# A change to a kernel

A Trainium2 kernel in raw Bass. Each change is traced through the code before it is run; then its result is given, and at the end why.

## The inputs

From the reference program:

~~~python
D_MODEL = 2048
BATCH = 1
SEQ = 256
DEPTH = 1
CHUNK = 64
EPS = 1e-6
S5_GROUPS = 32
S5_GROUP_DIM = 16
S5_WIDTH = S5_GROUPS * S5_GROUP_DIM
S5_STATE = 64
S5_DT_MIN = 1e-3
S5_DT_MAX = 1e-1
HG_HEADS = 6
HG_DK = 128
HG_DV = 128
HG_KEY_WIDTH = HG_HEADS * HG_DK
HG_WIDTH = HG_HEADS * HG_DV
ML_HEADS = 4
ML_DH = 192
ML_WIDTH = ML_HEADS * ML_DH
ML_CONV = 4
MIX_WIDTH = S5_WIDTH + HG_WIDTH + ML_WIDTH
N_BRANCH = 3
FFN_DIM = 5632
FFN_CONV = 3
IN_WIDTHS = (S5_WIDTH,
             HG_KEY_WIDTH, HG_KEY_WIDTH,
             HG_WIDTH, HG_WIDTH,
             ML_WIDTH, ML_WIDTH, ML_WIDTH,
             ML_HEADS, ML_HEADS,
             N_BRANCH * D_MODEL)
IN_TOTAL = 12040
_first_inputs = first_inputs
_narrow_inputs = first_inputs
MLA_HEADS = 8
Q_LORA = 512
KV_LORA = 512
QK_NOPE = 128
QK_ROPE = 64
V_DIM = 128
ROPE_THETA = 10000.0
Q_BLOCK = 128
DIL_HEADS = 8
DIL_DIM = 128
DIL_PATTERNS = ((128, 1), (512, 4), (2048, 16))
DIL_BLOCK = 64
N_BRANCH_2 = 2
def setup_inputs(seed=0):
    out = dict(first_inputs(seed))
    for name, value in second_inputs(seed + 1).items():
        if name != "x":
            out[name + "_2"] = value
    return out
def setup_inputs(seed=0):
    import zlib
    import numpy as np
    out = dict(_drawn_inputs(seed))
    spreads = {}
    factors = {'g_mix_2': 8.0,
     'b_gate_2': 8.0,
     'g_cq_2': 8.0,
     'w_uq_2': 8.0,
     'g_ckv_2': 8.0,
     'w_ukv_2': 6.286,
     'g_q_nope_2': 8.0,
     'g_q_rope_2': 8.0,
     'g_k_nope_2': 8.0,
     'g_k_rope_2': 8.0,
     'g_q_dil_2': 64.0,
     'g_k_dil_2': 64.0,
     'w_o_mla_2': 6.285,
     'g_ffn_2': 29.765}
    for name, (base, spread) in spreads.items():
        noise = np.random.default_rng([zlib.crc32(name.encode()), seed]).standard_normal(out[name].shape)
        drawn = base * np.exp(spread * noise) if base else spread * noise
        out[name] = __import__('jax').numpy.asarray(drawn.astype(out[name].dtype))
    for name, factor in factors.items():
        out[name] = (out[name] * factor).astype(out[name].dtype)
    return out
~~~

## The kernel

This version passes the check below. Parts that the changes do not touch are left out, as marked.

~~~python
from contextlib import ExitStack
import numpy as np
import concourse.bass as bass
from concourse import mybir
F32 = mybir.dt.float32
R32 = mybir.dt.float32r
I32 = mybir.dt.int32
ALU = mybir.AluOpType
ACT = mybir.ActivationFunctionType
AX = mybir.AxisListType
P = 128
T = 256
TB = T // P
D = 2048
KT = D // P
EPS = 1e-6
RING = 4
UNIT = KT * P
# ... lines 19 to 33 left out
SPLIT_UP = 34
# ... lines 35 to 41 left out
PI_IN = 3.1415925
VEC = [("mix_norm", 16), ("final_norm", 16), ("ffn_norm", 16), ("g_mix", 16), ("g_ffn", 16),
       ("b_gate", 32), ("ffn_conv", 4 * 88), ("ml_conv", 5 * 6), ("s5_d", 4), ("b_glu", 4), ("hg_lb", 6),
       ("hg_norm", 6), ("ml_norm", 6), ("g_cq", 4), ("g_ckv", 4), ("g_q_nope", 1), ("g_k_nope", 1),
       ("g_q_rope", 2), ("g_k_rope", 2), ("g_q_dil", 1), ("g_k_dil", 1), ("lam_re", 16), ("lam_im", 16),
       ("log_dt", 16), ("b_ig", 1), ("b_fg", 1)]
VAT, _n = {}, 0
for _name, _w in VEC:
    VAT[_name] = _n
    _n += _w
VCOLS = _n
U0, CX0, F0, O0, Q0, OG0 = 0, 4, 10, 16, 22, 28
M_TILES = 34
PIECES = []
for _h in range(ML):
    _j = 3 * (_h // 2)
    PIECES.append([(_j, 0, 128, 0), (_j + 1, 0, 64, 128)] if _h % 2 == 0
                  else [(_j + 1, 64, 128, 0), (_j + 2, 0, 128, 64)])
HEAD_ORDER = [8, 9, 10, 0, 11, 1, 12, 2, 13, 3, 14, 4, 15, 5, 6, 7]
# ... lines 61 to 66 stand in the diff
    return (2, c - 2 * KT) if c >= 2 * KT else ((1 if c < 20 else 0), c - KT)
def gate_tile(c):
    for first, last, at in ((0, 20, 62), (20, 38, 28), (38, 46, 82), (46, 48, 90)):
        if first <= c < last:
            return at + c - first
GATE_TILE = {gate_of(c): gate_tile(c) for c in range(GATES)}
WHOLE2 = 3
SPLIT2 = IN2 + GATES2 + TOKENS2
class Count:
    def __init__(self, sem):
        self.sem, self.base, self.i, self.per, self.k = sem, 0, None, 0, 0
    def add(self, n=1):
        self.k += n
    def value(self):
        if self.i is None or self.per == 0:
            return self.base + self.k
        return self.i * self.per + (self.base + self.k)
    def enter(self, i, per):
        self.base, self.k, self.i, self.per = self.base + self.k, 0, i, per
# ... lines 86 to 88 left out
class Units:
    def __init__(self, landed, rounded, lowered, consumed, drained):
        self.pos = 0
        self.landed, self.rounded, self.lowered, self.consumed, self.drained = (
            [Count(s) for s in sems] for sems in (landed, rounded, lowered, consumed, drained))
    def next(self, drained=True, split=False):
        s = self.pos % RING
        self.pos += 1
        self.landed[s].add(16)
        before, free = self.consumed[s].value(), self.drained[s].value()
        self.consumed[s].add()
        if split:
            self.rounded[s].add()
            self.lowered[s].add()
        if drained:
            self.drained[s].add()
        return s, self.landed[s].value(), before, self.consumed[s].value(), free
# ... lines 106 to 111 left out
    def leave(self, n):
        self.pos += (n - 1) * self.turns * RING
        for c in self.landed + self.rounded + self.lowered + self.consumed + self.drained:
            c.leave(n)
    def skip(self, n, drained=True, split=False):
        for _ in range(n):
            self.next(drained, split)
    def align(self, slot):
        while self.pos % RING != slot:
            self.pos += 1
    def token_flags(self, odd):
        return [(q < 2) == odd for q in range(RING)]
    def token_banks(self, odd):
        return [(self.pos + q) % RING for q, kept in enumerate(self.token_flags(odd)) if kept]
    def skip_tokens(self, groups, first=False):
        for g in range(groups):
            for kept in self.token_flags((g % 2 == 1) != first):
                self.next(kept, True)
    def all_drained(self):
        return [(c.sem, c.value()) for c in self.drained]
def build(nc, t, out):
    with ExitStack() as ctx:
        def sb(name, shape, dt=F32):
            return ctx.enter_context(nc.sbuf_tensor(name, shape, dt))
        def alias(name, base, shape, at=0, more=0):
# ... lines 137 to 142 stand in the diff
        vec = sb("vec", [P, VCOLS])
        cst = sb("cst", [P, 3, P])
        pick = sb("pick", [P, 3, 2 * HEADS - 1])
        w_if = sb("w_if", [P, KT, 32 + ML])
        ones = sb("ones", [P, P])
        acol = sb("acol", [P, TB, ML])
        lb = sb("lb", [P, 4, HG])
        s5c = sb("s5c", [P, 16, S5_STATES])
        s5p = sb("s5p", [P, S5_STEPS, 2, S5_STATES])
        small = sb("small", [P, 2, 8])
        xms = sb("xms", [P, T])
        xrs = sb("xrs", [P, T])
        xtmp = sb("xtmp", [P, T])
        sb("arena_pad", [P, -nc.sbuf_base % 128 // 4])
        ARENA = nc.sbuf_bytes_remaining // 4 // 16 * 16
        arena = sb("arena", [P, ARENA])
        arena_base = nc.sbuf_base - ARENA * 4
        def tiles(at, n):
            assert at + n * T <= ARENA, (at + n * T, ARENA)
            return arena[:, at:at + n * T].rearrange("p (k t) -> p k t", t=T)
        w_low = alias("w_low", ring_base, [P, RING, UNIT])
        w_high = alias("w_high", arena_base, [P, RING, UNIT], 94, W_SHIFT)
        mix_high, mix_low = (alias(f"mix_{n}", arena_base, [P, KT, T], a) for n, a in (("high", 46), ("low", 62)))
        in2_early = alias("in2_early", hT_base, [P, 8, 2, T])
        in2_mid = alias("in2_mid", arena_base, [P, 3, 2, T], 88)
        in2_next = alias("in2_next", arena_base, [P, 1, 2, T], 127)
        in2_late = alias("in2_late", arena_base, [P, KT - LATE, 2, T], 0)
        in2 = [part[:, k] for part, n in ((in2_early, 8), (in2_mid, 3), (in2_next, 1), (in2_late, KT - LATE))
               for k in range(n)]
        in2_high, in2_low = [x[:, 0] for x in in2], [x[:, 1] for x in in2]
        out_both = alias("out_both", arena_base, [P, 2, KT, T], 46)
# ... lines 174 to 183 stand in the diff
        ups = [part[:, k] for part in (up_early, up_late) for k in range(8)]
        acts_both = alias("acts_both", arena_base, [P, 2, FF_TILES, T], 0)
        acts_low, acts_high = acts_both[:, 0], acts_both[:, 1]
        MT = tiles(0, M_TILES)
        VN = arena[:, 34 * T:46 * T].rearrange("p (b h c) -> p b h c", b=TB, c=P)
        W = 94 * T
        CONV, CA, QH, KH = tiles(78 * T, 6), MT[:, CX0:CX0 + 6], tiles(W + 6 * T, 6), tiles(W + 12 * T, 6)
        rows = arena[0:ML, W + 18 * T:W + 24 * T].rearrange("p (k t) -> p k t", t=T)
        MB, TH = tiles(W + 24 * T, 4), tiles(W + 28 * T, 4)
        PM = arena[:, W:W + 6 * T].rearrange("p (h c) -> p h c", h=ML)
        HH, MSQ = CA, QH
        HK, HPR, HX1 = tiles(W, 6), tiles(W + 6 * T, 6), tiles(W + 12 * T, 6)
        HX0, HF, HQ = MT[:, CX0:CX0 + 6], MT[:, F0:F0 + 6], MT[:, Q0:Q0 + 6]
        PD = tiles(W + 18 * T, 6)
        PO = arena[:, W + 24 * T:W + 27 * T].rearrange("p (h c) -> p h c", h=HG)
        hmask = arena[:, W + 33 * T:W + 37 * T].bitcast(I32).rearrange("p (l c) -> p l c", l=8)
        HO, HSQ = HX1, HX0
        SR, SI = tiles(W, 4), tiles(W + 4 * T, 4)
# ... lines 202 to 204 left out
        s5_b, s5_c = arena[:, 12 * T:16 * T], arena[:, W + 12 * T:W + 16 * T]
        c_re, c_im, c_new, c_tmp = (arena[:, a * T:(a + 2) * T].rearrange("p (n c) -> p n c", c=S5_ROWS)
                                    for a in (106, 108, 102, 104))
        powers = arena[:, 90 * T:94 * T].rearrange("p (j n a) -> p j n a", j=4, a=S5_SIDE)
        ACTS = tiles(0, FF_TILES)
        cv = tiles(127 * T, 4)
        sum2, square2 = arena[:, 129 * T:130 * T], arena[:, 130 * T:131 * T]
        final_rs, mix2_rs = arena[:, 42 * T:43 * T], arena[:, 43 * T:44 * T]
        in2_rs = arena[:, 44 * T:45 * T]
        P2 = tiles(8 * T, 26)
        VD = arena[:, 34 * T:42 * T].rearrange("p (b h c) -> p b h c", b=TB, c=P)
# ... lines 216 to 218 left out
        VM = arena[:, 86 * T:94 * T].rearrange("p (b h c) -> p b h c", b=TB, c=P)
# ... lines 220 to 228 left out
        bank = [ctx.enter_context(nc.psum_tensor(f"bank{i}", [P, 2, T], F32)) for i in range(4)]
# ... lines 230 to 232 left out
        def sem(name):
            return ctx.enter_context(nc.semaphore(name))
# ... lines 235 to 238 left out
        drained = [sem(f"bank_drained{s}") for s in range(RING)]
# ... lines 240 to 248 left out
        norm_mean, norm_rooted, norm_done = sem("norm_mean"), sem("norm_rooted"), sem("norm_done")
        norm_rows, norm_spread = sem("norm_rows_ready"), sem("norm_rows_spread")
        conv_ready, conv_act, qk_ready = sem("ml_conv_ready"), sem("ml_conv_act"), sem("ml_qk_ready")
        if_summed, rows_abs, rows_log, rows_ready, rows_thr = (sem("ml_if_summed"), sem("ml_rows_abs"),
                                                               sem("ml_rows_log"), sem("ml_rows_ready"),
                                                               sem("ml_rows_threshold"))
        cast_done, cast_taken = sem("ml_broadcast_done"), sem("ml_broadcast_taken")
        ml_scored, ml_arg, ml_exp, ml_p = sem("ml_scored"), sem("ml_arg"), sem("ml_exp"), sem("ml_p")
        ml_den_taken = sem("ml_den_taken")
        ml_den, ml_rden, ml_num, ml_h = sem("ml_den"), sem("ml_rden"), sem("ml_num"), sem("ml_h")
        ml_done = sem("ml_done")
        hg_x, hg_scored, hg_taken, hg_out, hg_kept = (sem("hg_x"), sem("hg_scored"), sem("hg_taken"),
                                                      sem("hg_out"), sem("hg_kept"))
        hg_done = sem("hg_done")
        lb_arg, lb_exp = sem("hg_bound_arg"), sem("hg_bound_exp")
        s5_arg, s5_fn = sem("s5_arg"), sem("s5_function")
        s5_fed, s5_in, s5_states = sem("s5_fed"), sem("s5_input_turned"), sem("s5_states")
        s5_c_made = sem("s5_output_matrix_made")
        s5_pre, s5_gelu = sem("s5_pre"), sem("s5_gelu")
# ... lines 268 to 273 stand in the diff
        half_consumed = [sem(f"half_consumed{s}") for s in range(RING)]
        silu_pair, ff_done, conv_made = sem("silu_pair"), sem("ff_act_done"), sem("ff_conv_made")
        half_copied = sem("ff_low_half_copied")
        x_normed, gains_made = sem("x_normalised"), sem("mix2_gains_made")
        raw_squared2, raw_summed2 = sem("raw_squared_with_gain"), sem("raw_squares_with_gain_summed")
        merged_rounded, merged_lowered = sem("merged_rounded"), sem("merged_lowered")
        y_rounded, y_lowered = sem("y_rounded"), sem("y_lowered")
        y2_rounded, y2_lowered = sem("y2_rounded"), sem("y2_lowered")
        raw_rounded, raw_lowered = sem("raw_rounded"), sem("raw_lowered")
        raw_squared, raw_summed = sem("raw_squared"), sem("raw_squares_summed")
        acts_rounded, acts_lowered = sem("acts_rounded"), sem("acts_lowered")
        last_acts_lowered = sem("last_acts_lowered")
        down_drained = [sem(f"down_drained{b}") for b in range(2)]
        at_scored, at_max, at_exp, at_p = sem("at_scored"), sem("at_max"), sem("at_exp"), sem("at_p")
        at_turned, at_pt, at_out, at_kept = sem("at_turned"), sem("at_pt"), sem("at_out"), sem("at_kept")
        at_bias = sem("at_bias")
        in2_made, gate2_summed, gate2_done = sem("in2_made"), sem("gate2_summed"), sem("gate2_done")
        key_turned = sem("key_rope_turned")
        block = ctx.enter_context(nc.Block())
# ... lines 293 to 332 left out
        def _(sp):
# ... lines 334 to 365 left out
            halves = Units(half_landed, half_rounded, half_lowered, half_consumed, drained)
            def load_half(src, cols=HALF, after=None):
                s, _, before, _, _ = halves.next(False)
# ... lines 369 to 374 left out
            def load_gate(c):
                m, n = gate_of(c)
                for half in range(2):
                    load_half(t["w_gates"][KT * m + n][:, half * HALF:(half + 1) * HALF])
            for part in range(2):
                for half in range(2):
                    c = slice(half * 4 * ML_DH, (half + 1) * 4 * ML_DH)
# ... lines 382 to 390 left out
            for c in range(21, GATES - 1):
                load_gate(c)
            free = [c.value() for c in halves.consumed]
            load_gate(GATES - 1)
            free[2:] = [c.value() for c in halves.consumed[2:]]
            for half in range(2):
                load_half(t["w_glu"][0][:, half * HALF:(half + 1) * HALF])
            glu = [c.value() for c in halves.consumed[0:2]]
# ... lines 399 to 404 left out
            load_over(t["w_branch"][0], [(0, free[0]), (1, free[1])])
            load_over(t["w_branch"][1], [(2, free[2]), (3, free[3])])
            load_over(t["w_branch"][2], [(0, glu[0]), (1, glu[1])])
            load_over(t["w_branch"][3], [(2, free[2]), (3, free[3])])
# ... lines 409 to 436 left out
        def _(pe):
# ... lines 438 to 442 left out
            def mm(o, lhsT, rhs, first=True, last=True):
                return nc.tensor.matmul(o, lhsT, rhs, start=first, stop=last)
# ... lines 445 to 448 left out
            def unit(body):
                s, there, _, _, free = units.next()
                pe.wait_ge(landed[s], there)
                if not isinstance(free, int) or free > 0:
                    pe.wait_ge(drained[s], free)
                body(s).then_inc(consumed[s], 1)
            def unit_split(body, bank_used=True):
                s, _, _, _, free = units.next(split=True)
                pe.wait_ge(lowered[s], units.lowered[s].value())
                if bank_used and (not isinstance(free, int) or free > 0):
                    pe.wait_ge(drained[s], free)
# ... lines 460 to 580 left out
            def down(m):
                pe.wait_ge(acts_lowered, SPLIT_UP * (m + 1))
                with pe.Fori(0, 8) as i:
# ... lines 584 to 586 left out
                    for b in range(2):
                        pe.wait_ge(down_drained[b], down_free[b].value())
                        down_free[b].add()
# ... lines 590 to 610 left out
                    norm[0] += 1
                    pe.wait_ge(ones_set, 1)
                    pe.wait_ge(start_summed, 1)
                    for k in range(4):
                        last = mm(bank[RING][:, 1], ones[:], hT[:, k], k == 0, k == 3)
                    last.then_inc(norm_summed, 1)
            for j in range(RING):
                unit_split(project_split(mix_highs, mix_lows), bank_used=False)
            unit_split(project_split(mix_highs, mix_lows))
            pe.wait_ge(cst_landed, 48)
            pe.wait_ge(norm_done, 1)
            turn_factor(xrs)
            unit_split(project_split(mix_highs, mix_lows))
            for g in range(3):
                tokens(g % 2 == 1, mix_highs, mix_lows)
            rounds_split(6, project_split(mix_highs, mix_lows))
            pe.wait_ge(h_normed, KT)
            for k in range(KT):
# ... lines 629 to 655 stand in the diff
                if part:
                    pe.wait_ge(qk_ready, 1)
                for h in range(ML):
                    if h % 2 == 0:
                        s = take_half()
                    for o, q0, q1, e in PIECES[h]:
                        for n, (k, _, _, _) in enumerate(PIECES[h]):
                            c = (2 * (h % 2) + n) * ML_DH + e
                            last = mm(bank[4 + o // 2][q0:q1, o % 2], half_raw[:, s, c:c + q1 - q0], CA[:, k],
                                      n == 0, n == 1)
                    if h % 2:
                        last.then_inc(half_consumed[s], 1)
            pe.wait_ge(h_lowered, RING)
            gate()
            pe.wait_ge(rows_ready, 1)
            pe.wait_ge(qk_ready, 2)
            for b in range(TB):
                mm(bank[4][:, 0, b * ML:(b + 1) * ML], rows[:, 2, b * P:(b + 1) * P], ident[0:ML, 0:ML])
# ... lines 674 to 773 left out
            for c in range(GATES_FED, GATES):
# ... lines 775 to 779 left out
                for k in range(S5_TILES):
                    c = (f % 2 * S5_TILES + k) * P
                    last = mm(bank[4 + f // 2][:, f % 2], half_raw[:, s, c:c + P], GA[:, k], k == 0, k == 3)
                if f % 2:
                    last.then_inc(half_consumed[s], 1)
            y = [(u_high[:, k], y_low[:, U0 + k]) for k in range(4)]
            for m, at in enumerate((Q0, O0)):
                y += [(y_high[:, 6 * m + k], y_low[:, at + k]) for k in range(6)]
            def branch_parts(s, first):
                for o, lo, hi in ((bank[s][:, 1], 4, 10), (bank[RING + s][:, 0], 10, 16)):
                    if first and lo == 4:
                        pe.wait_ge(y_lowered, 2)
                    for k in range(lo, hi):
                        mm3(o, s, k, *y[k], k == lo, k == hi - 1)
            def branch_s5(s):
                for k in range(4):
                    last = mm3(bank[s][:, 0], s, k, *y[k], k == 0, k == 3)
                return last
            def branches(s):
# ... lines 799 to 804 stand in the diff
                if not isinstance(free, int) or free > 0:
                    pe.wait_ge(drained[s], free)
                branch_parts(s, j == 0)
                pair.append(s)
            pe.wait_ge(y_lowered, 3)
            for s in pair:
                branch_s5(s).then_inc(consumed[s], 1)
            for j in range(2):
                unit_split(branches)
            rounds_split(3, branches)
            merged_out(out_both)
            raw_unit(lambda waits: project_pairs(ups, waits))
            for j in range(3):
                unit_split(project_pairs(ups))
            rounds_split(21, project_pairs(ups))
            down(0)
            raw_unit(lambda waits: project_pairs(in2, waits), second=True)
            unit_split(project_pairs(in2))
            rounds_split(2, project_pairs(in2))
# ... lines 824 to 959 left out
        def _(act):
# ... lines 961 to 964 left out
            def link(ins):
                ins.then_inc(act_chain, 1)
                chain.add()
# ... lines 968 to 985 left out
            def round_weights(cols):
                s, there, _, _, _ = ahead.next(False, split=True)
                act.wait_ge(landed[s], there)
                A(w_high[:, s, 0:cols], ring[:, s, 0:cols], ACT.Copy).then_inc(rounded[s], 1)
# ... lines 990 to 995 left out
            def tokens(dst, g, split, factor=None, first=False):
# ... lines 997 to 1003 left out
                for b in range(TB):
                    A(dst[:, b, 4 * g:4 * g + 4].rearrange("p h c -> p (h c)"), bank_row[banks[b]],
                      ACT.Copy, scale=1.0 if factor is None else factor[:, b, 0:1]).then_inc(drained[banks[b]], 1)
            def round_merged(n, high, whole):
                s, _, _, _, free = units.next()
                act.wait_ge(drained[s], free + 1)
                A(high[:, n], whole[:, n], ACT.Copy).then_inc(merged_rounded, 1)
            def merge(high, whole, split):
                if not split:
                    ahead.skip(units.pos + KT - ahead.pos, False)
# ... lines 1014 to 1024 left out
            def round_raw(gain):
                norm[0] += 1
                def high(n):
                    s, _, _, _, free = units.next()
                    act.wait_ge(drained[s], free + 1)
                    A(ups[n][:, 0], xT[:, n], ACT.Copy, scale=v(gain, n)).then_inc(raw_rounded, 1)
# ... lines 1031 to 1038 left out
            def round_down_raw():
                def high(n):
                    A(in2_high[n], xT[:, n], ACT.Copy, scale=s5c[:, 0, n:n + 1]).then_inc(raw_rounded, 1)
# ... lines 1042 to 1078 left out
            for g in range(4):
                act.wait_ge(x_landed[g], 16)
                for k in range(4 * g, 4 * g + 4):
                    A(mix_high[:, k], xT[:, k], ACT.Copy, scale=v("mix_norm", k)).then_inc(start_rounded, 1)
# ... lines 1083 to 1092 left out
            for j in range(10):
                while ahead.pos <= j + AHEAD:
# ... lines 1095 to 1109 left out
            link(A(acol[:], bank[RING + 1][:, 1, 0:TB * ML].rearrange("p (b h) -> p b h", h=ML), ACT.Copy))
            for g in range(3):
                tokens(VN, g, True, acol)
            def apply(n, function):
                s, _, _, _, free = units.next()
                act.wait_ge(drained[s], free + 1)
                A(MT[:, n], MT[:, n], function).then_inc(mix_done, 1)
            def applied(at, n, function):
                with act.Fori(0, n) as i:
                    units.enter(i)
                    ahead.enter(i, drained=0, split=1)
                    for j in range(RING):
                        round_weights(UNIT)
                        apply(bass.ds(i * RING + (at + j), 1), function)
                units.leave(n)
                ahead.leave(n)
            applied(F0, 3, ACT.Sigmoid)
            applied(Q0, 2, ACT.Silu)
            for j in range(RING):
                if j < AHEAD:
# ... lines 1130 to 1144 stand in the diff
                    act.wait_ge(half_landed[s], there)
                    A(half_high[:, s], half_raw[:, s], ACT.Copy).then_inc(half_rounded[s], 1)
            act.wait_ge(conv_ready, 1)
            A(CA, CONV, ACT.Silu).then_inc(conv_act, 1)
            act.wait_ge(h_normed, KT)
            for q in range(RING):
                A(h_high[:, 4 * q:4 * q + 4], hT[:, 4 * q:4 * q + 4], ACT.Copy).then_inc(h_rounded, 1)
            act.wait_ge(rows_abs, 1)
            link(A(rows[:, 0], rows[:, 0], ACT.Exp, scale=-1.0))
            A(rows[:, 0], rows[:, 0], ACT.Ln, bias=1.0).then_inc(rows_log, 1)
            for n, (dst, scale) in enumerate(((QH, 1.0), (KH, ML_DH ** -0.5))):
                halves.next(False)
                s, _, _, there, _ = halves.next(False)
                act.wait_ge(half_consumed[s], there)
                for j in range(3):
                    last = A(dst[:, 2 * j:2 * j + 2], bank[4 + j][:], ACT.Copy, scale=scale)
                last.then_inc(qk_ready, 1)
                if n:
# ... lines 1163 to 1167 left out
            A(acol[:], bank[4][:, 0, 0:TB * ML].rearrange("p (b h) -> p b h", h=ML), ACT.Copy)
            for j in range(2):
                last = A(MB[:, 2 * j:2 * j + 2], bank[5 + j][:], ACT.Copy)
# ... lines 1171 to 1174 left out
            for j in range(2):
                last = A(TH[:, 2 * j:2 * j + 2], bank[5 + j][:], ACT.Copy)
# ... lines 1177 to 1195 left out
            for j in range(3):
                last = A(HO[:, 2 * j:2 * j + 2], bank[4 + j][:], ACT.Copy)
# ... lines 1198 to 1210 left out
            for m, at in enumerate((Q0, O0)):
                A(y_high[:, 6 * m:6 * m + 6], MT[:, at:at + 6], ACT.Copy).then_inc(y_rounded, 1)
# ... lines 1213 to 1216 left out
            for c in range(GATES_FED + 1, GATES - 1):
# ... lines 1218 to 1220 left out
            gate(GATES - 1)
            halves.next(False)
            s, _, _, there, _ = halves.next(False)
            act.wait_ge(half_consumed[s], there)
            for f in range(S5_TILES):
                last = A(MT[:, U0 + f], bank[4 + f // 2][:, f % 2], ACT.Sigmoid, bias=v("b_glu", f))
# ... lines 1227 to 1229 left out
            A(u_high[:], MT[:, U0:U0 + S5_TILES], ACT.Copy).then_inc(y_rounded, 1)
# ... lines 1231 to 1233 left out
            def round_act(n):
                A(acts_high[:, bass.ds(n, 1)], ACTS[:, bass.ds(n, 1)], ACT.Copy).then_inc(acts_rounded, 1)
            def copy_half():
                p = (units.pos - 1) % RING
# ... lines 1238 to 1240 left out
                A(xms[:], bank[s][:, 1], ACT.Copy).then_inc(half_copied, 1)
            def pair_round(i, cols, late, first=False):
                for j in range(2):
# ... lines 1244 to 1252 left out
                    convs.add()
# ... lines 1254 to 1256 left out
                    acts.add()
# ... lines 1258 to 1268 left out
            def feed_forward():
                half = SPLIT_UP // 2
                pair_round(0, [UNIT] * RING, (False, True), first=True)
                pair_rounds(1, half - 1, (True, True))
                pair_round(half, [UNIT] * RING, (True, False))
                pair_rounds(half + 1, 20 - half, (False, False))
                last = FF_TILES - 2
                pair_round(21, [UNIT] * 2 + [DOWN * P] * 2, (False, False))
                act.wait_ge(consumed[(units.pos - 1) % RING], units.consumed[(units.pos - 1) % RING].value())
                A(acts_high[:, SPLIT_UP:last], ACTS[:, SPLIT_UP:last], ACT.Copy).then_inc(acts_rounded, 1)
                act.wait_ge(ff_done, acts.value())
                A(acts_high[:, last:], ACTS[:, last:], ACT.Copy).then_inc(acts_rounded, 1)
# ... lines 1281 to 1291 left out
            for u in range(IN2 + GATES2):
# ... lines 1293 to 1295 left out
                if u == 14:
                    act.wait_ge(factor_turned, 2)
                    link(A(acol[:], bank[RING + 1][:, 1, 0:TB * ML].rearrange("p (b h) -> p b h", h=ML), ACT.Copy))
# ... lines 1299 to 1306 left out
                A(G2[:, g], G2[:, g], ACT.Sigmoid, bias=v("b_gate", g)).then_inc(gate2_done, 1)
# ... lines 1308 to 1322 left out
            def latent_drain(j, dst):
                s, _, _, there, _ = units.next()
                act.wait_ge(consumed[s], there)
                for half in range(2):
                    last = A(dst[half], bank[latent_banks(j) + half][:], ACT.Copy)
                last.then_inc(drained[s], 1)
            def four(x, j):
                return [x[:, 4 * j + 2 * half:4 * j + 2 * half + 2] for half in range(2)]
# ... lines 1331 to 1333 left out
            act.wait_ge(drained[(units.pos - 1) % RING], units.drained[(units.pos - 1) % RING].value())
# ... lines 1335 to 1338 left out
            act.wait_ge(drained[(units.pos - 1) % RING], units.drained[(units.pos - 1) % RING].value())
            act.wait_ge(drained[(units.pos - 2) % RING], units.drained[(units.pos - 2) % RING].value())
# ... lines 1341 to 1344 left out
            act.wait_ge(drained[(units.pos - 1) % RING], units.drained[(units.pos - 1) % RING].value())
            act.wait_ge(drained[(units.pos - 2) % RING], units.drained[(units.pos - 2) % RING].value())
# ... lines 1347 to 1352 left out
            def slope(d):
                A(BS[d % 2], band[:, 0:2], ACT.Copy, scale=SLOPES[d]).then_inc(at_bias, 1)
# ... lines 1355 to 1368 left out
            def keep(i):
# ... lines 1370 to 1372 left out
                A(high[:, h % HEADS], bank[OUTPUT][:, 0], ACT.Copy).then_inc(y2_rounded, 1)
                A(whole[:, h % HEADS], bank[OUTPUT][:, 0], ACT.Copy).then_inc(at_kept, 1)
# ... lines 1375 to 1378 left out
            ahead.skip(units.pos - ahead.pos, False)
            units.align(1)
            ahead.align(1)
            for i in range(2 * HEADS):
# ... lines 1383 to 1389 left out
                A(PS[i % 2], bank[TURNED][:], ACT.Copy).then_inc(at_pt, 1)
# ... lines 1391 to 1400 left out
        def _(dve):
# ... lines 1402 to 1405 left out
            M, ADD, SUB, MAX, MIN = ALU.mult, ALU.add, ALU.subtract, ALU.max, ALU.min
            def link(ins):
                ins.then_inc(dve_chain, 1)
                chain.add()
# ... lines 1410 to 1412 left out
            def tt(o, a, b, op=M):
                return V.tensor_tensor(o, a, b, op)
# ... lines 1415 to 1581 left out
            for u in range(MIX):
                while ahead.pos < min(MIX, max(u + AHEAD + 1, u // 2 + 6)):
# ... lines 1584 to 1592 left out
                if u == 3:
                    s5_angles_shifted()
                if u == 10:
                    hg_bounds()
                if u == 11:
                    s5_first_power()
                if 12 <= u < 20:
                    s5_power(u - 11) if u - 11 < S5_STEPS else s5_input_factors()
                if 20 <= u < 20 + ML_TILES:
                    last = ml_conv(u - 20)
                    if u == 19 + ML_TILES:
                        last.then_inc(conv_ready, 1)
                if 20 + ML_TILES <= u < 28 + ML_TILES:
                    s5_table((u - 20 - ML_TILES) // 4, (u - 20 - ML_TILES) % 4)
                if u >= MIX - KT:
                    k = u - (MIX - KT)
                    stt(hT[:, k], xT[:, k], v("mix_norm", k), xrs[:]).then_inc(h_normed, 1)
            drained_all()
# ... lines 1611 to 1617 stand in the diff
                    tt(half_low[:, s], half_raw[:, s], half_high[:, s].bitcast(F32), SUB).then_inc(half_lowered[s], 1)
            dve.wait_ge(if_summed, 1)
            link(V.tensor_scalar(rows[:, 2], bank[7][0:ML, 0], v("b_ig", 0, ML), None, ADD))
            link(V.tensor_scalar(rows[:, 3], bank[7][32:32 + ML, 0], v("b_fg", 0, ML), None, ADD))
            stt(rows[:, 0], rows[:, 3], -1.0, rows[:, 3], M, MAX).then_inc(rows_abs, 1)
            link(V.tensor_scalar(rows[:, 3], rows[:, 3], 0.0, None, MIN))
            for q in range(RING):
                k = slice(4 * q, 4 * q + 4)
                dve.wait_ge(h_rounded, q + 1)
                tt(h_low[:, k], hT[:, k], h_high[:, k].bitcast(F32), SUB).then_inc(h_lowered, 1)
            dve.wait_ge(rows_log, 1)
            link(tt(rows[:, 3], rows[:, 3], rows[:, 0], SUB))
            link(V.memset(rows[:, 4], 1.0))
            link(V.tensor_tensor_scan(rows[:, 1], rows[:, 4], rows[:, 3], 0.0, M, ADD))
            link(tt(rows[:, 2], rows[:, 2], rows[:, 1], SUB))
            link(V.tensor_tensor_scan(rows[:, 3], rows[:, 2], rows[:, 2], 0.0, MAX, MAX))
            tt(rows[:, 4], rows[:, 1], rows[:, 3], ADD).then_inc(rows_ready, 1)
            lower_gate()
# ... lines 1636 to 1690 left out
            def halves(ap, B):
                return ap.rearrange("p k t -> p (k t)").rearrange("p (n two b) -> p n two b", two=2, b=B)
            def meet(lvl):
                B = 1 << (lvl - 1)
# ... lines 1695 to 1697 left out
                x, q, k, pf, pr = (halves(a, B) for a in (X, HQ, HK, HF, HPR))
# ... lines 1699 to 1789 left out
                    V.tensor_tensor_scan(tmp_r[:, n], m, SR[:, n], 0.0, M, ADD)
                    last = V.tensor_tensor_scan(tmp_i[:, n], m, SI[:, n], 0.0, M, ADD)
                    if n == 1:
                        lower_gate()
                link(last)
                lower_gate()
                link(tt(SR, turn_c, tmp_r))
                link(tt(SI, turn_s, tmp_r))
                link(tt(tmp_r, turn_s, tmp_i))
                tt(tmp_i, turn_c, tmp_i).then_inc(s5_states, 1)
                dve.wait_ge(s5_states, f + 1)
                if f == 0:
                    s5_output_matrix(1)
                lower_gate()
            for c in range(GATES_FED, GATES):
                lower_gate()
                if c == GATES_FED + 1:
                    s5_kept(S5_TILES - 1)
            for m, at in enumerate((Q0, O0)):
# ... lines 1809 to 1817 stand in the diff
            dve.wait_ge(y_rounded, 3)
            tt(y_low[:, U0:U0 + S5_TILES], MT[:, U0:U0 + S5_TILES], u_high[:].bitcast(F32), SUB).then_inc(y_lowered, 1)
            merges = [0]
            def merge(pair, third, high, low, split):
                base = merges[0]
                merges[0] += 1
                if not split:
                    ahead.skip(units.pos + KT - ahead.pos, False)
                def lower_merged(n):
                    dve.wait_ge(merged_rounded, KT * base + n + 1)
                    tt(low[:, n], out_sum[:, n], high[:, n].bitcast(F32), SUB).then_inc(merged_lowered, 1)
                for n in range(KT):
                    s, _, _, there, free = units.next()
                    if split or n >= KT - AHEAD:
                        lower_weights(UNIT)
                    if n > 1:
                        lower_merged(n - 2)
                    if n == KT - 1:
                        lower_merged(n - 1)
                    dve.wait_ge(consumed[s], there)
                    two = pair(n)
                    gated = tt(two, two, bank[s][:])
                    if third:
                        gated.then_inc(dve_chain, 1)
                        chain.add()
                        gated = tt(third(n), third(n), bank[RING + s][:, 0])
                    link(gated)
# ... lines 1845 to 1849 left out
                    if n == KT - 1:
                        dve.wait_ge(drained[s], free + 1)
# ... lines 1852 to 1863 left out
            def residual_raw(gain):
                def low(n):
                    lower_raw(n, ups[n][:, 0], ups[n][:, 1], v(gain, n))
                for n in range(KT):
                    s, _, _, there, free = units.next()
# ... lines 1869 to 1878 left out
                    if n == KT - 1:
                        dve.wait_ge(drained[s], free + 1)
# ... lines 1881 to 1918 left out
                                lower_weights(cols[4 * b + q])
                        dve.wait_ge(consumed[s], there)
                        n = i * 2 + b
                        x = xT[:, bass.ds(n, 1)]
                        link(tt(x, x, bank[4 + b][:, 0:1], ADD))
                        tt(x, x, bank[4 + b][:, 1:2], ADD).then_inc(down_drained[b], 1)
                with dve.Fori(0, 7) as i:
                    units.enter(i, turns=2, drained=0)
                    ahead.enter(i, turns=2, drained=0, split=1)
                    chain.enter(i, 2)
                    turn(i, [DOWN * P] * 8)
                units.leave(7)
                ahead.leave(7)
                chain.leave(7)
                turn(7, [DOWN * P] * 6 + [after] * AHEAD)
            def gate_pair(n):
                a, b = GATE_TILE[0, n], GATE_TILE[1, n]
                return tiles(a * T, b - a + 1)[:, ::b - a]
# ... lines 1937 to 1942 stand in the diff
            residual_raw("ffn_norm")
            pairs, convs, acts = Count(silu_pair), Count(conv_made), Count(acts_rounded)
            halves = Count(half_copied)
            def convolved(n, half, o, s):
                def w(c):
                    return vec[:, bass.ds(n * 4 + (VAT["ffn_conv"] + c), 1)]
                x = xtmp[:]
                halves.add()
                dve.wait_ge(half_copied, halves.value())
                tt(x, bank[s][:, 0], xms[:], ADD).then_inc(drained[s], 1)
                dve.wait_ge(drained[s], units.drained[s].value())
                link(tt(x, x, xrs[:]))
                link(V.tensor_scalar(o, x, w(2), w(3), M, ADD))
                link(stt(o[:, 1:], x[:, 0:T - 1], w(1), o[:, 1:], M, ADD))
                last = stt(o[:, 2:], x[:, 0:T - 2], w(0), o[:, 2:], M, ADD)
                made_half(last, half)
            def made_half(last, half):
                if half == 0:
                    last.then_inc(conv_made, 1)
                    convs.add()
# ... lines 1963 to 1965 left out
            def scaled(n, half, o, s):
                halves.add()
                dve.wait_ge(half_copied, halves.value())
                tt(o, bank[s][:, 0], xms[:], ADD).then_inc(drained[s], 1)
                dve.wait_ge(drained[s], units.drained[s].value())
                made_half(tt(o, o, xrs[:]), half)
            def pair_round(i, cols, made, first=False):
                for j in range(2):
                    for half in range(2):
                        s, _, _, there, _ = units.next()
                        lower_weights(cols[2 * j + half])
                        if first and 2 * j + half == 0:
                            raw_root()
                        dve.wait_ge(consumed[s], there)
                        made(i * RING + (2 * j + half), half, cv[:, 2 * j + half], s)
                    pairs.add()
# ... lines 1982 to 1984 left out
            def feed_forward(made, links):
                acts.add(SPLIT_UP)
                pair_round(0, [UNIT] * RING, made, first=True)
                with dve.Fori(0, 20) as i:
# ... lines 1989 to 1992 left out
                    halves.enter(i, RING)
# ... lines 1994 to 1999 left out
                halves.leave(20)
                convs.leave(20)
                pair_round(21, [UNIT] * 2 + [DOWN * P] * 2, made)
                for part in (slice(SPLIT_UP, FF_TILES - 2), slice(FF_TILES - 2, FF_TILES)):
                    acts.add()
# ... lines 2005 to 2010 left out
            base = units.pos
# ... lines 2012 to 2037 left out
            dve.wait_ge(drained[(units.pos - 1) % RING], units.drained[(units.pos - 1) % RING].value())
# ... lines 2039 to 2079 left out
            def key_step():
                root = root_step()
                for half in range(2):
                    last = stt(KR[:, half], KR[:, half], v("g_k_rope", half), root[:, 0])
# ... lines 2084 to 2090 left out
            def lower_ahead(u):
                while ahead.pos - base < min(SPLIT2, u + AHEAD + 1):
# ... lines 2093 to 2140 left out
            for half in range(2):
                for g in range(2):
                    k = 2 * half + g
                    last = stt(QR[:, k], QR[:, k], v("g_q_rope", half), root[:, g])
# ... lines 2145 to 2185 left out
            ahead.skip(units.pos - ahead.pos, False)
# ... lines 2187 to 2206 left out
        def _(pool):
# ... lines 2208 to 2210 left out
            def lower_acts():
                with pool.Fori(0, SPLIT_UP) as i:
                    acts.enter(i, 1)
                    acts.add()
# ... lines 2215 to 2218 left out
                acts.add(2)
# ... lines 2220 to 2246 left out
def host_layout(g):
    a = {}
    w = g["w_in"][0]
    at = np.cumsum([0, 512, 768, 768, 768, 768, 768, 768, 768, 4, 4])
# ... lines 2251 to 2258 left out
        for n, (_, lo, hi, e) in enumerate(PIECES[h]):
# ... lines 2260 to 2338 left out
    for lvl in range(1, 8):
        B = 1 << (lvl - 1)
# ... lines 2341 to 2356 left out
~~~

## The check

Each version is built for the chip and then run in the instruction-level simulator with its race detector on. The run must end, and the outputs must be finite and agree with the reference within bounds. A version can fail by a data race, a semaphore race, a deadlock, NaN or inf, wrong values, a read of memory that it has not written, or a refusal by the build. The simulator fills memory that was never written with NaN and refuses most reads of bytes that still belong to an earlier tile.

## Change 1, to the kernel above

~~~diff
--- before.py
+++ after.py
@@ -61,6 +61,7 @@
 IN2, GATES2, TOKENS2 = 26, 32, 8
 GATES, HALF = 48, UNIT // 2
 GATES_FED = 46
+GATE_BANKS = [1, 3, 2]
 def gate_of(c):
     if c < KT:
         return (0 if c < 4 else 1), c
@@ -137,6 +138,7 @@
             return nc.alloc_sbuf_tensor_at(name, shape, R32, offset=base + at * T * 4 + more)
         ring = sb("ring", [P, RING, UNIT])
         ring_base = nc.sbuf_base - RING * UNIT * 4
+        sb("ring_pad", [P, 32])
         xT = sb("xT", [P, KT, T])
         hT = sb("hT", [P, KT, T])
         hT_base = nc.sbuf_base - KT * T * 4
@@ -174,10 +176,11 @@
         out_high, out_low = out_both[:, 0], out_both[:, 1]
         y_high, y_low = alias("y_high", arena_base, [P, 12, T], 4), alias("y_low", arena_base, [P, M_TILES, T], 0)
         u_high = alias("u_high", arena_base, [P, S5_TILES, T], 127)
-        h_high, h_low = alias("h_high", arena_base, [P, KT, T], 46), alias("h_low", hT_base, [P, KT, T])
+        h_both = alias("h_both", hT_base, [P, 2, (arena_base - hT_base) // (4 * T) + 46, T])
+        h_low, h_high = h_both[:, 0, 0:KT], h_both[:, 1, 0:KT]
         half_raw = ring[:, 0:2].rearrange("p s (q c) -> p (s q) c", c=HALF)
         half_low = alias("half_low", ring_base, [P, RING, HALF])
-        half_high = alias("half_high", ring_base, [P, RING, HALF], 2 * UNIT // T)
+        half_high = alias("half_high", ring_base, [P, RING, HALF], 2 * UNIT // T, 64)
         y2_all, y2_band = alias("y2_all", arena_base, [P, HEADS, T], 0), alias("y2_band", arena_base, [P, HEADS, T], 26)
         y2_low = alias("y2_low", arena_base, [P, 26, T], 0)
         up_early, up_late = alias("up_early", hT_base, [P, 8, 2, T]), alias("up_late", arena_base, [P, 8, 2, T], 78)
@@ -268,6 +271,7 @@
         s5_gate, s5_done = sem("s5_gate"), sem("s5_done")
         s5_b_landed, s5_c_landed, s5_out = sem("s5_b_landed"), sem("s5_c_landed"), sem("s5_out")
         h_rounded, h_lowered = sem("h_rounded"), sem("h_lowered")
+        gate_copied, gate_added, gate_done = sem("gate_half_copied"), sem("gate_halves_added"), sem("gate_done")
         half_landed = [sem(f"half_landed{s}") for s in range(RING)]
         half_rounded = [sem(f"half_rounded{s}") for s in range(RING)]
         half_lowered = [sem(f"half_lowered{s}") for s in range(RING)]
@@ -629,27 +633,29 @@
                 last = mm(bank[7][0:32 + ML, 0], w_if[:, k], hT[:, k], k == 0, k == KT - 1)
             last.then_inc(if_summed, 1)
             halves = Units(half_landed, half_rounded, half_lowered, half_consumed, drained)
-            halves.drained = units.drained
+            gated = [0]
             def take_half():
                 s, there, _, _, _ = halves.next(False)
                 pe.wait_ge(half_landed[s], there)
                 return s
             def gate():
-                at = (halves.pos + 1) % RING
-                free = halves.drained[at].value()
-                if free > 0:
-                    pe.wait_ge(drained[at], free)
+                n = gated[0]
+                gated[0] += 1
+                at = GATE_BANKS[n % 3]
+                if n < 3:
+                    pe.wait_ge(drained[at], units.drained[at].value())
+                else:
+                    pe.wait_ge(gate_added, n - 2)
                 for half in range(2):
-                    s, _, _, _, _ = halves.next(half == 1, True)
+                    s, _, _, _, _ = halves.next(False, True)
                     pe.wait_ge(half_rounded[s], halves.rounded[s].value())
                     for j in range(KT // 2):
                         k, c = KT // 2 * half + j, slice(j * P, (j + 1) * P)
-                        mm(bank[at][:, 0], half_high[:, s, c], h_high[:, k], k == 0, False)
-                        mm(bank[at][:, 0], half_high[:, s, c], h_low[:, k], False, False)
+                        mm(bank[at][:], half_high[:, s, c], h_both[:, :, k], k == 0, False)
                     pe.wait_ge(half_lowered[s], halves.lowered[s].value())
                     for j in range(KT // 2):
                         k, c = KT // 2 * half + j, slice(j * P, (j + 1) * P)
-                        last = mm(bank[at][:, 0], half_low[:, s, c], h_high[:, k], False, k == KT - 1)
+                        last = mm(bank[at][:, 1], half_low[:, s, c], h_high[:, k], False, k == KT - 1)
                     last.then_inc(half_consumed[s], 1)
             pe.wait_ge(conv_act, 1)
             for part in range(2):
@@ -799,6 +805,7 @@
                 branch_parts(s, False)
                 return branch_s5(s)
             pair = []
+            pe.wait_ge(gate_added, GATES)
             for j in range(2):
                 s, _, _, _, free = units.next(split=True)
                 pe.wait_ge(lowered[s], units.lowered[s].value())
@@ -1130,15 +1137,23 @@
                     round_weights(UNIT)
                 apply(Q0 + 2 * RING + j, ACT.Silu)
             halves = Units(half_landed, half_rounded, half_lowered, half_consumed, drained)
-            halves.drained = units.drained
             halves_ahead = Units(half_landed, half_rounded, half_lowered, half_consumed, drained)
             halves_ahead.skip(4, False)
             def gate(c):
                 halves.next(False, True)
-                s, _, _, there, _ = halves.next(True, True)
+                s, _, _, there, _ = halves.next(False, True)
                 act.wait_ge(half_consumed[s], there)
                 at = gate_tile(c)
-                A(arena[:, at * T:(at + 1) * T], bank[s][:, 0], ACT.Sigmoid).then_inc(drained[s], 1)
+                A(arena[:, at * T:(at + 1) * T], bank[GATE_BANKS[c % 3]][:, 0], ACT.Copy).then_inc(gate_copied, 1)
+                if c >= 3:
+                    gate_function(c - 3)
+                if c == GATES - 1:
+                    for last in range(c - 2, GATES):
+                        gate_function(last)
+            def gate_function(c):
+                act.wait_ge(gate_added, c + 1)
+                at = gate_tile(c)
+                A(arena[:, at * T:(at + 1) * T], arena[:, at * T:(at + 1) * T], ACT.Sigmoid).then_inc(gate_done, 1)
             def round_gate():
                 for half in range(2):
                     s, there, _, _, _ = halves_ahead.next(False, split=True)
@@ -1611,7 +1626,16 @@
             dve.wait_ge(mix_done, 24)
             half_units = Units(half_landed, half_rounded, half_lowered, half_consumed, drained)
             half_units.skip(4, False)
+            gates = [0]
+            def add_gate(c):
+                dve.wait_ge(gate_copied, c + 1)
+                at = gate_tile(c)
+                x = arena[:, at * T:(at + 1) * T]
+                tt(x, x, bank[GATE_BANKS[c % 3]][:, 1], ADD).then_inc(gate_added, 1)
             def lower_gate():
+                if gates[0] >= 3:
+                    add_gate(gates[0] - 3)
+                gates[0] += 1
                 for half in range(2):
                     s, _, _, _, _ = half_units.next(False, split=True)
                     dve.wait_ge(half_rounded[s], half_units.rounded[s].value())
@@ -1809,9 +1833,9 @@
                 dve.wait_ge(y_rounded, m + 1)
                 tt(y_low[:, at:at + 6], MT[:, at:at + 6], y_high[:, 6 * m:6 * m + 6].bitcast(F32), SUB)\
                     .then_inc(y_lowered, 1)
-            for c in range(GATES):
-                units.drained[2 * c % RING + 1].add()
             lower_weights(UNIT)
+            for c in range(GATES - 3, GATES):
+                add_gate(c)
             dve.wait_ge(s5_gate, 1)
             tt(MT[:, U0:U0 + 4], MT[:, U0:U0 + 4], GA).then_inc(s5_done, 1)
             lower_weights(UNIT)
@@ -1937,6 +1961,7 @@
             def gate_third(n):
                 at = GATE_TILE[2, n]
                 return arena[:, at * T:(at + 1) * T]
+            dve.wait_ge(gate_done, GATES)
             merge(gate_pair, gate_third, out_high, out_low, True)
             c2, c3 = VAT["final_norm"], VAT["g_mix"]
             tt(s5c[:, 0], vec[:, c2:c2 + KT], vec[:, c3:c3 + KT]).then_inc(gains_made, 1)
~~~

### Trace

1. Hunks in order.
 - `GATE_BANKS = [1, 3, 2]`: gate n uses PSUM bank 1, 3 or 2.
 - `ring_pad` [P,32]: 128 bytes after `ring`.
 - `h_both` over `hT_base`, with `h_low`, `h_high` as its slices; `half_high` moves 64 bytes up.
 - Semaphores `gate_copied`, `gate_added`, `gate_done`.
 - PE `gate()`: new bank choice, waits, and a 512-column matmul; `drained` is no longer counted for gates.
 - PE: wait `gate_added` 48 before the branches.
 - ACT `gate(c)`: Copy of `[:, 0]`, Sigmoid three gates later.
 - DVE: `add_gate`, called in `lower_gate` and three times at the end; the `units.drained` adds go.
 - DVE: wait `gate_done` 48 before `merge`.

2. Does `h_both[:, 1]` begin at arena tile 46? The middle size is `(arena_base - hT_base) // (4 * T) + 46`, a floor, so the difference must be a multiple of 1024 or `h_high` slides into tile 45, the end of `VN`.
 After `hT` (16384 bytes): vec has 586 columns, 2344 bytes. The others are cst 1536, w_if 16*36*4 = 2304, ones 512, acol 32, lb 96, small 64 and three T rows 3072. With 8 heads, pick is 180. With 16 states and 8 steps (both constants left out, but `lam_re` is 16 wide and the powers run at u 12 to 18), s5c is 1024 and s5p 1024.
 The sum is 12188. `arena_pad` rounds the base to 128, giving 12288 = 12*1024 if `ring` starts aligned; padding small tiles to 32 bytes gives 12224, which also rounds to 12288. So the difference is 28672 = 28 tiles, the middle size is 74, and `h_high` starts at hT_base + 74 tiles = arena tile 46, its old place. Closed under those constants.

3. Space. The ring, pad, xT, hT and the rest come to 32768 + 128 + 16384 + 16384 + 12288 = 77952 bytes. The Trainium skill's SBUF page leaves about 208 KiB, 212992 bytes, so about 135040 remain for the arena, 131.875 tiles. The highest printed uses end at 131 (`tiles(127 * T, 4)`, `u_high` at 127 + 4, `hmask` to W + 37 T). These fit with several hundred bytes over. `h_both` ends at arena tile 120, inside.

4. `half_high` now covers ring bytes 16384+64 to 32768+64; the last 64 lie in `ring_pad`. `half_raw` and `half_low` end at 16384, so there is no overlap. Half slot 1 now spills 64 bytes into ring unit 3. Which loads can strike it?
 Gate 46 uses half slots 0 and 1, gate 47 slots 2 and 3, and glu slots 0 and 1. `load_over(t["w_branch"][0], [(0, free[0]), (1, free[1])])` waits for gate 46 only; as glu then occupies raw slots 0 and 1 in ring unit 0, this load goes to ring unit 2. `w_branch[1]` goes to unit 3 and waits for slots 2 and 3 after gate 47, on the same queue after the slot 1 wait. The spill is thus covered by `free[1]`.
 At the start, ACT's last `apply` calls wait for drained in all four banks, so earlier ring units are consumed before any half is rounded.

5. PE matmul. `mm(bank[at][:], half_high[:, s, c], h_both[:, :, k], k == 0, False)` has 2*256 = 512 moving columns and 2 KiB of fp32 output: exactly one bank, the maximum. The middle step is 74*256 = 18944 elements, under 32768, and is inside the partition span of one tensor. Column half 0 gathers high*low and half 1 high*high; then `half_low * h_high` adds to half 1. The three products are those of the old code, summed across two halves.
 `start` is set only for k = 0, clearing the whole bank once; k = 8 of the second half has start False. Half 0 gets no stop flag. The Trainium skill's PSUM page says last_mm has no observable effect and that a synchronised mid-group read is allowed. On the chip that closes it.

6. Bank reuse. For n = 0, 1, 2, PE waits `drained[at]` on `units.drained[at].value()`, all units issued so far on banks 1, 3, 2. For n = 3 it waits `gate_added` 1: gate 0 added. For n = 47 it waits 45: gate 44 added, same bank (44 % 3 = 2 = 47 % 3). The DVE add of c waits `gate_copied` c+1, so both readers are finished, and ACT and DVE never read one bank together. ACT's Copy waits `half_consumed` of the gate's second half, the last matmul. Bank 2 is new to the gates; lines 674 to 773 are left out, so another use of bank 2 there cannot be checked. The printed head work uses banks 4 and up.

7. Steady deadlock question: ACT `gate(c)` blocks on `gate_added` c-2 in `gate_function(c - 3)`. That add is the first act of DVE's `lower_gate` call c. ACT has already waited for gate c to be consumed, which needs PE's `half_lowered` wait, which needs that same `lower_gate` to have run. So the wait is already met. In the other direction, `lower_gate(c)` waits for Copy c-3, which needs gate c-3 consumed; that gate was lowered three calls earlier. With two gates of half slots, rounding of c needs c-2 consumed anyway. No cycle.

8. Tail. ACT at c = 47 copies, runs function 44, then 45 to 47, needing `gate_added` 48. DVE's last adds stand after `lower_weights(UNIT)`, which waits for ACT's rounding of the first branch unit. Is that rounding before `gate(GATES - 1)` on ACT? Lines 1213 to 1220 are left out. If it came after, ACT and DVE would wait on each other. The load of `w_branch[0]` waits only on gate 46, so it can be rounded before gate 47, and three lines stand just before `gate(GATES - 1)`. Nothing printed puts it after; DVE lowers this unit before the `s5_gate` wait, which fits an early round. The two `y_rounded` waits earlier on DVE are served by printed ACT lines before the gate. No cycle is shown.

9. Counts. The old code shared `halves.drained = units.drained` on PE and ACT and added by hand on DVE; all three go together, and the ACT increment of `drained[s]` goes too. `next(False, ...)` keeps consumed, rounded and lowered counts as before. SP's `halves` already used `next(False)` with its own counter. Later `free` values therefore agree on all engines. The lost protection, branches overwriting undrained gate banks, is replaced by `pe.wait_ge(gate_added, GATES)`.

10. Gate tiles. Tile 62+c and the others are written by ACT Copy, updated by DVE after `gate_copied`, and read and rewritten by ACT after `gate_added`; `merge` reads after `gate_done` 48. Each tile belongs to one gate (62..81, 28..45, 82..91), none in `h_high` (46..61) or `w_high` (from 94). Each new semaphore has one incrementing engine, whose increments come from an in-order queue, and thresholds are exact counts.

11. Weighing. No fault is established. The riskiest new access is the write of bank `GATE_BANKS[n % 3]` with both halves live, closed by `pe.wait_ge(gate_added, n - 2)`. What remains open is the place of the first branch rounding on ACT, hidden uses of bank 2, and the alignment of `h_both`, which comes out exact. The forecast is a pass, with a tail deadlock the next likeliest.

Verdict before the run: it passes the check (chance of passing: 77 in 100).

### Result

The version passed the check.

## Why change 1 passed

A near version read memory that it had not written, or went out of bounds:

~~~text
RuntimeError: Attempt to read data for sbuf tensor h_both_63 (id: 39) accessed memory that's potentially conflicting with
  - h_high_61 (line 138, 
~~~

From that version to this one:

~~~diff
--- before.py
+++ after.py
@@ -177,6 +177,6 @@
         y_high, y_low = alias("y_high", arena_base, [P, 12, T], 4), alias("y_low", arena_base, [P, M_TILES, T], 0)
         u_high = alias("u_high", arena_base, [P, S5_TILES, T], 127)
-        h_high, h_low = alias("h_high", arena_base, [P, KT, T], 46), alias("h_low", hT_base, [P, KT, T])
         h_both = alias("h_both", hT_base, [P, 2, (arena_base - hT_base) // (4 * T) + 46, T])
+        h_low, h_high = h_both[:, 0, 0:KT], h_both[:, 1, 0:KT]
         half_raw = ring[:, 0:2].rearrange("p s (q c) -> p (s q) c", c=HALF)
         half_low = alias("half_low", ring_base, [P, RING, HALF])
@@ -1146,8 +1146,9 @@
                 at = gate_tile(c)
                 A(arena[:, at * T:(at + 1) * T], bank[GATE_BANKS[c % 3]][:, 0], ACT.Copy).then_inc(gate_copied, 1)
-                if c:
-                    gate_function(c - 1)
+                if c >= 3:
+                    gate_function(c - 3)
                 if c == GATES - 1:
-                    gate_function(c)
+                    for last in range(c - 2, GATES):
+                        gate_function(last)
             def gate_function(c):
                 act.wait_ge(gate_added, c + 1)
@@ -1833,7 +1834,7 @@
                 tt(y_low[:, at:at + 6], MT[:, at:at + 6], y_high[:, 6 * m:6 * m + 6].bitcast(F32), SUB)\
                     .then_inc(y_lowered, 1)
+            lower_weights(UNIT)
             for c in range(GATES - 3, GATES):
                 add_gate(c)
-            lower_weights(UNIT)
             dve.wait_ge(s5_gate, 1)
             tt(MT[:, U0:U0 + 4], MT[:, U0:U0 + 4], GA).then_inc(s5_done, 1)
~~~

The place most likely to break is the combined moving operand `h_both[:, :, k]`. It reads the low and high halves of h in one matmul, and the high half lies `(arena_base - hT_base) // (4 * T) + 46` tiles past the low one.

In the near version the high half was written under another name, `h_high = alias("h_high", arena_base, [P, KT, T], 46)`, and read as `h_both`. The simulator refused that: a read for `h_both_63` met memory "potentially conflicting with" `h_high_61`. The message names this pair; its list is cut off after the first entry. The rule, from the message, is that the simulator refuses most reads, through one allocation, of bytes last written through another that overlaps it.

The line that keeps this version clear of that refusal is `h_low, h_high = h_both[:, 0, 0:KT], h_both[:, 1, 0:KT]`. ACT's `A(h_high[...])` and DVE's `tt(h_low[...])` now write `h_both` itself, so writer and reader share one name and the addresses agree by construction.

The gate banks hold by counts: PE waits `gate_added` n - 2 before reusing a bank, after both readers of gate n - 3.

On a chip. No chip run of this version is shown, and a pass in the simulator leaves that open.

The trace in hindsight. The verdict was right, but the trace never tested the point that failed nearby: steps 2 and 5 checked where `h_both` lies, not under which name its bytes are written.

Step 4 is not contradicted, but part of it is inferred: "this load goes to ring unit 2" for `w_branch[0]` follows from the printed waits and from glu holding ring unit 0, while the body of `load_over` is left out.

Step 2's 28 tiles rest on unprinted constants, and step 3 on the arena's total; the pass settles both. Step 8 rested on left-out lines, and the pass settles that tail order, along with the doubt about bank 2 in step 6. Step 8 is wrong that all of lines 1213 to 1220 are left out: the loop header `for c in range(GATES_FED + 1, GATES - 1):` is printed among them, and with 46 and 48 its range is empty.

To carry over. When one operand is made to span two buffers through a new alias, check that each half is written through that same alias before the first read, as well as that the addresses coincide.
